# A change to a kernel

A Trainium2 kernel in raw Bass. Each change is traced through the code before it is run; then its result is given, and at the end why.

## The inputs

From the reference program:

~~~python
D_MODEL = 1024
BATCH = 1
SEQ = 256
DEPTH = 2
GRID_W = 64
CTX_LEN = 256
N_MIXERS = 4
D_FF = -(-8 * D_MODEL // (3 * 256)) * 256
DEEPNORM_ALPHA = (2 * DEPTH) ** 0.25
DEEPNORM_BETA = (8 * DEPTH) ** -0.25
LN_EPS = 1e-5
RMS_EPS = 1e-6
ROPE_BASE = 10000.0
CHUNK = 64
NEG_INF = -1e30
RET_HEADS = 4
RET_DK = D_MODEL // RET_HEADS
RET_DV = 2 * RET_DK
NA_HEADS = 16
NA_DH = D_MODEL // NA_HEADS
NA_WIN_ROWS = 8
NA_WIN_COLS = 16
NA_QBLOCK_W = 16
NA_BAND_W = NA_QBLOCK_W + NA_WIN_COLS
MLA_HEADS = 16
MLA_NOPE = 64
MLA_ROPE = 32
MLA_V = 64
MLA_Q_LORA = 512
MLA_KV_LORA = 256
MLA_QBLOCK = 128
HG_EXPAND = 128
HG_HEADS = D_MODEL // HG_EXPAND
HG_DI = D_MODEL // HG_HEADS
HG_FDIM = HG_HEADS * HG_EXPAND
DN_HEADS = 8
DN_HEAD_DIM = 128
DN_WIDTH = DN_HEADS * DN_HEAD_DIM
DN_CONV = 4
DN_CHUNK = 64
DA_HEADS = 12
DA_HEAD_DIM = 64
DA_WIDTH = DA_HEADS * DA_HEAD_DIM
DA_PATTERNS = ((128, 1), (512, 4), (2048, 16))
DA_BLOCK = 128
ALIBI_MAX_EXP = 8.0
D_FF_2 = 2816
N_ADA = 9
def setup_inputs(seed=0):
    out = dict(first_inputs(seed))
    for name, value in second_inputs(seed + 1).items():
        if name != "x":
            out[name + "_2"] = value
    return out
def setup_inputs(seed=0):
    import zlib
    import numpy as np
    out = dict(_drawn_inputs(seed))
    spreads = {}
    factors = {'ada_b': 5.332,
     'ln_g': 2.697,
     'na_rpb': 8.0,
     'ln_ffn1_2': 8.0,
     'ln_mix_2': 8.0,
     'ln_ffn2_2': 8.0,
     'a_log_2': 2.702,
     'dn_norm_2': 8.0,
     'final_norm_2': 2.832}
    for name, (base, spread) in spreads.items():
        noise = np.random.default_rng([zlib.crc32(name.encode()), seed]).standard_normal(out[name].shape)
        drawn = base * np.exp(spread * noise) if base else spread * noise
        out[name] = __import__('jax').numpy.asarray(drawn.astype(out[name].dtype))
    for name, factor in factors.items():
        out[name] = (out[name] * factor).astype(out[name].dtype)
    return out
~~~

## The kernel

This version passes the check below. Parts that the changes do not touch are left out, as marked.

~~~python
from contextlib import ExitStack, contextmanager
import numpy as np
import concourse.bass as bass
from concourse import mybir
F32 = mybir.dt.float32
F32R = mybir.dt.float32r
ALU = mybir.AluOpType
ACT = mybir.ActivationFunctionType
AX = mybir.AxisListType
P = 128
T = 256
D = 1024
KD = D // P
# ... lines 14 to 17 left out
RMS_EPS = 1e-6
RING = 4
# ... lines 20 to 23 left out
NA_H, NA_COLS, GRID = 16, 31, 64
DN_H = 8
DA_H, DA_DH = 12, 64
DA_W = DA_H * DA_DH
HALF = P // 2
NLEV = 7
TRI = 3 * P
IN_Z, IN_BA = 3 * D, 4 * D
IN_DA = IN_BA + 2 * DN_H
# ... lines 33 to 36 left out
    ident = np.eye(P)
    ones = np.ones((P, P))
# ... lines 39 to 41 left out
    rows, cols = (t // GRID).astype(np.float32), (t % GRID).astype(np.float32)
# ... lines 43 to 66 left out
    slope = np.broadcast_to(-(2.0 ** (-8.0 * np.arange(1, DA_H + 1) / DA_H))[None, :], (P, DA_H))
    block2 = np.concatenate([dd, lnc, gt, le, incl, strict] + lev + [slope], 1)
    return [np.ascontiguousarray(x, dtype=np.float32) for x in (first, block1, block2)]
class Program:
    def __init__(self, nc, counted):
# ... lines 72 to 80 left out
        for engine in ("pe", "dve", "act", "pool"):
            self.sem("done_" + engine, engine)
            self.last[engine] = ("done_" + engine,)
            self.sem("settled_" + engine)
        self.sem("settled_sp")
    def sem(self, name, owner=None):
        self.sems[name] = self.nc.alloc_semaphore(name)
        self.base[name] = 0
        self.owner[name] = owner
        return name
    def at(self, name):
        v = self.base[name]
        for label, var in self.loops:
            k = self.counted.get((label, name), 0)
            if k:
                v = var * k + v
        return (name, v)
    def now(self, engine):
        return [self.at(name) for name in self.last[engine]]
    def wait(self, engine, *values):
        for v in values:
            if v is not None and not (isinstance(v[1], int) and v[1] <= 0):
                self.eng[engine].wait_ge(self.sems[v[0]], v[1])
    def up(self, ins, name, n=1):
        ins.then_inc(self.sems[name], n)
        self.base[name] += n
        if self.owner[name]:
            self.last[self.owner[name]] = (name,)
        return self.at(name)
# ... lines 110 to 116 left out
    def fence(self):
        now = {e: self.now(e) for e in self.last}
        for e in now:
            self.wait(e, *[v for o in now for v in now[o]])
# ... lines 121 to 124 left out
        before = dict(self.base)
# ... lines 126 to 140 left out
def build(nc, a, out, slopes, upto=99):
    p = Program(nc, slopes)
    V, S, G, TE, SY = nc.vector, nc.scalar, nc.gpsimd, nc.tensor, nc.sync
    fixed = ExitStack()
    def sb(stack, name, shape, dt=F32):
        return stack.enter_context(nc.sbuf_tensor(name, shape, dt))
# ... lines 147 to 153 left out
    sq = sb(fixed, "squares", [P, KD, T])
    table0 = sb(fixed, "ident_ones", [P, 2 * P])
    ident, ones = table0[:, 0:P], table0[:, P:2 * P]
# ... lines 157 to 161 left out
    stat = [sb(fixed, f"stat{i}", [P, 2 * T]) for i in range(3)]
    small = sb(fixed, "small", [P, 64])
# ... lines 164 to 166 left out
    banks = [nc.alloc_psum_tensor(f"bank{i}", [P, 512], F32) for i in range(8)]
    GB = [[banks[0], banks[1]], [banks[2], banks[3]]]
    AB = banks[4:8]
    arrived = [p.sem(f"weights_arrived{i}") for i in range(RING)]
    slot_read = [p.sem(f"slot_read{i}", "dve") for i in range(RING)]
    used = [p.sem(f"weights_used{i}", "pe") for i in range(2)]
    evac = [p.sem(f"evacuated{i}", "dve") for i in range(2)]
    vecs = p.sem("vectors_arrived")
    st = {"slot": 0, "pair": 0, "set": 0, "staged": [], "side": []}
    def load(parts):
        s = st["slot"]
        st["slot"] = (s + 1) % RING
        p.wait("sp", p.at(slot_read[s]))
# ... lines 180 to 191 left out
        hi, lo, src = w_hi[b][:, 0:n], w_lo[b][:, 0:n], raw[s][:, 0:n]
        t = act(hi, src, ACT.Copy, after=[p.at(arrived[s]), p.at(used[b])])
        dve(V.tensor_tensor, lo, src, hi.bitcast(F32), ALU.subtract, after=[t], also=slot_read[s])
        st["staged"].append((s, b, parts[0].shape[1]))
    def slab(compute, evacuate, keep_set=False):
# ... lines 197 to 200 left out
        p.wait("pe", p.at(slot_read[s]), p.at(evac[i]))
# ... lines 202 to 209 left out
    def wview(b, kc, c):
        return [x[b][:, 0:kc * c].rearrange("p (k c) -> p k c", k=kc) for x in (w_hi, w_lo)]
    def passes(out_, l, r, first, last):
        TE.matmul(out_, l[0], r[0], start=first, stop=False)
        TE.matmul(out_, l[0], r[1], start=False, stop=False)
        return TE.matmul(out_, l[1], r[0], start=False, stop=last)
    def feature_major(out_, w, c0, act_, toks, kc=KD, k0=0, first=True, last=True):
        for k in range(kc):
            m = passes(out_, [x[:, k, c0:c0 + P] for x in w], [x[:, k0 + k, toks] for x in act_],
                       first and k == 0, last and k == kc - 1)
        return m
    def token_major(out_, w, c0, c1, act_, tok0, kc=KD):
        for k in range(kc):
            m = passes(out_, [x[:, k, tok0:tok0 + P] for x in act_], [x[:, k, c0:c1] for x in w],
                       k == 0, k == kc - 1)
        return m
    def stream(n, parts, one, m=RING, side=None):
        turns = (n - 1) // m
# ... lines 228 to 243 left out
    def wv(ap):
        return ap.rearrange("(k p) n -> p k n", p=P)
    def cols(v, c0, n):
        return v[:, :, bass.ds(c0, n)]
# ... lines 248 to 254 left out
    side_acc = sb(b1, "side_sums", [P, 2 * SIDE1])
# ... lines 256 to 275 left out
    x_in = p.sem("tokens_arrived")
    for g, srcs in enumerate(groups):
        r0 = 0
        for s_ in srcs:
            vector_load(rows[r0:r0 + s_.shape[0], g, :], s_)
            r0 += s_.shape[0]
    for half, src in enumerate((a["x"], a["ctx"])):
        p.up(SY.dma_start(tok[:, half, :, :], src[0].rearrange("(a p) n -> p a n", p=P)), x_in, 16)
    p.wait("pe", p.at(vecs))
# ... lines 285 to 291 left out
    for e in ("dve", "act"):
        p.wait(e, p.at(vecs))
    def ada_first(wk, dst, bias):
        with ExitStack() as f:
            row = sb(f, "modulation_rows", [2, 6 * D])
            def one(n):
# ... lines 298 to 301 left out
                p.wait("pe", p.at(arrived[s]), p.at(slot_read[(s - 2) % RING]))
# ... lines 303 to 313 left out
                m = TE.transpose(AB[0][:, 2 * n:2 * n + 2], row[:, n * P:(n + 1) * P], ident[0:2, 0:2])
            t = p.up(m, "done_pe")
            dve(V.tensor_tensor, dst, AB[0][:, 0:12 * KD].rearrange("p (n v) -> p n v", v=2),
                bias.unsqueeze(2).broadcast_to([P, 6 * KD, 2]), ALU.add, after=[t])
            p.fence()
    side_in = [p.sem(f"side_arrived{i}") for i in range(2)]
    side_read = [p.sem(f"side_read{i}", "dve") for i in range(2)]
    def side_steps(wk, c0, width, vec_cols):
        def step(k):
            i = k % 2
            buf = side_w[i][:, 0:width]
            p.wait("sp", p.at(side_read[i]))
            p.up(SY.dma_start(buf, wk[:, k, bass.ds(c0, width)]), side_in[i], 16)
            p.wait("dve", p.at(side_in[i]), *p.now("dve"), *p.now("pe") if k == 0 else [])
            for n, v in enumerate(vec_cols):
                acc, c = side_acc[:, n * width:(n + 1) * width], cact[:, v + k:v + k + 1]
                also = side_read[i] if n == len(vec_cols) - 1 else None
                if k == 0:
                    dve(V.tensor_scalar, acc, buf, c, None, ALU.mult, also=also)
                else:
                    dve(V.scalar_tensor_tensor, acc, buf, c, acc, ALU.mult, ALU.add, also=also)
        return [lambda k=k: step(k) for k in range(KD)]
    def side_finish(width, dst, bias):
        n = width // P
        p.wait("pe", *p.now("dve"))
        for v in range(len(dst)):
            for c in range(n):
                m = TE.matmul(AB[3][:, v * n + c:v * n + c + 1], side_acc[:, v * width + c * P:v * width + (c + 1) * P], ones[:, 0:1],
                              start=True, stop=True)
        t = p.up(m, "done_pe")
        for v, d_ in enumerate(dst):
            dve(V.tensor_tensor, d_, AB[3][:, v * n:(v + 1) * n], bias, ALU.add, after=[t])
    def column_sums(bank, src, n, width):
        for k in range(n):
            m = TE.matmul(bank, ones, src(k), start=k == 0, stop=k == n - 1)
        return p.up(m, "done_pe")
    def rsqrt(dst, src, scale, eps, after):
        t = dve(V.tensor_scalar, dst, src, scale, eps, ALU.mult, ALU.add, after=after)
        t = act(dst, dst, ACT.Sqrt, after=[t])
        return dve(V.reciprocal, dst, dst, after=[t])
    def bc(x, n):
        return x.unsqueeze(1).broadcast_to([P, n, x.shape[1]])
    def layer_norm(hx, gcol, bcol):
        p.wait("pe", *p.now("dve"))
        t = column_sums(AB[0][:, 0:T], lambda k: hx[:, k, :], KD, T)
        t = dve(V.tensor_scalar, stat[0][:, 0:T], AB[0][:, 0:T], 1.0 / D, None, ALU.mult, after=[t])
        for q in range(2):
            x = hx[:, 4 * q:4 * q + 4, :]
            t = dve(V.tensor_tensor, x, x, bc(stat[0][:, 0:T], 4), ALU.subtract, after=[t])
            t2 = act(sq[:, 4 * q:4 * q + 4, :], x, ACT.Square, after=[t], settled=True)
        p.wait("pe", t2)
        t = column_sums(AB[1][:, 0:T], lambda k: sq[:, k, :], KD, T)
        t = rsqrt(stat[1][:, 0:T], AB[1][:, 0:T], 1.0 / D, LN_EPS, [t])
        for q in range(2):
            x = hx[:, 4 * q:4 * q + 4, :]
# ... lines 369 to 376 left out
        return dve(V.tensor_tensor, lo, tmp, hi.bitcast(F32), ALU.subtract, after=[t, th])
    def split(x, hi, lo, after, settled=False):
        th = act(hi, x, ACT.Copy, after=after, settled=settled)
        return dve(V.tensor_tensor, lo, x, hi.bitcast(F32), ALU.subtract, after=[th])
    def feed_forward(gate_up, w_down, act_, out_one, side=None):
        with ExitStack() as f:
# ... lines 383 to 385 left out
            def up_one(i):
# ... lines 387 to 389 left out
                def compute(_, bank, __):
                    for c in range(2):
                        m = feature_major(bank[0][:, c * T:(c + 1) * T], w, c * P, act_, slice(0, T))
                    return m
                def evacuate(bank, t, raised):
                    t1 = act(gate[q][:, :], bank[0][:, 0:T], ACT.Silu, after=[t])
                    t2 = dve(V.tensor_tensor, prod[q][:, :], gate[q][:, :], bank[0][:, T:2 * T], ALU.mult,
                             after=[t1], also=raised)
                    hi, lo = (x[:, bass.ds(i, 1), :].rearrange("p a t -> p (a t)") for x in mid)
                    split(prod[q][:, :], hi, lo, [t2], settled=True)
                slab(compute, evacuate)
            stream(KF, lambda i: [cols(g_, i * P, P) for g_ in gate_up], up_one, m=2 * RING if side else RING,
                   side=side)
# ... lines 403 to 405 left out
            def parts(i, j):
                return [cols(wd[j % 2], i * 2 * P + (j // 2) * P, P)]
            def four(i, nxt):
                for j in range(4):
# ... lines 410 to 414 left out
                    def compute(_, bank, __):
                        return feature_major(bank[0][:, (j // 2) * T:(j // 2 + 1) * T], w, 0, mid, slice(0, T),
                                             kc=HK, k0=(j % 2) * HK, first=j % 2 == 0, last=j % 2 == 1)
                    def evacuate(bank, t, raised):
                        out_one(i * 2, bank[0][:, 0:T], t, None)
                        out_one(i * 2 + 1, bank[0][:, T:2 * T], t, raised)
# ... lines 421 to 425 left out
            if side:
                for i in range(KD // 2):
                    if i % 2 == 0:
                        finish = side(2 + i // 2)
# ... lines 430 to 437 left out
    def nm():
        names[0] += 1
        return f"tmp{names[0]}"
    cosT, sinT, dist, colwin = t1tab[:, 0:T], t1tab[:, T:2 * T], t1tab[:, 2 * T:4 * T], t1tab[:, 4 * T:4 * T + GRID]
    tab_t = p.up(SY.dma_start(t1tab[:, :], a["table1"]), p.sem("table1_arrived"), 16)
    pad_d = nc.dram_tensor("rpb_padded", [NA_H, 7, 2 * GRID], F32)
    exp_d = nc.dram_tensor("rpb_expanded", [GRID, NA_H * 7, GRID], F32)
    bias_sem = p.sem("bias_tables")
# ... lines 446 to 451 left out
    t = p.up(G.dma_start(pad_d[:, :, :].rearrange("h j c -> (h j) c"), pad[:, :]), bias_sem, 16)
    p.wait("pool", t)
    with p.loop(GRID) as c:
        p.up(G.dma_start(exp_d[bass.ds(c, 1), :, :].rearrange("o r c -> (o r) c"),
                         pad_d[:, :, bass.ds(GRID - 1 - c, GRID)].rearrange("h j c -> (h j) c")), bias_sem, 16)
    bias_t = p.at(bias_sem)
    p.wait("pe", p.at(x_in))
    for half in range(2):
        for tt in range(2):
# ... lines 461 to 471 left out
    def tail(layer, half, w13, w2, side=None):
# ... lines 473 to 502 left out
        for half in range(2):
# ... lines 504 to 511 left out
    with ExitStack() as f:
        am = [sb(f, nm(), [P, KD, 2 * T], F32R) for _ in range(2)]
# ... lines 514 to 524 left out
        wi = wv(a["ret_w_in"])
        with p.loop(RET_H) as hd:
# ... lines 527 to 535 left out
            with ExitStack() as g1:
# ... lines 537 to 539 left out
                for which, dst in enumerate((q, k_)):
# ... lines 541 to 544 left out
                    def compute(_, bank, __):
                        for c in range(2):
                            m = feature_major(bank[c][:, :], w, c * P, am, slice(0, 2 * T))
                        return m
                    def evacuate(bank, t, raised):
# ... lines 550 to 552 left out
                        A, B = tmp[0], tmp[1]
# ... lines 554 to 567 left out
                    def compute(_, bank, __):
                        for tt in range(4):
                            m = token_major(bank[tt // 2][:, (tt % 2) * T:(tt % 2 + 1) * T], w, 0, T, am, tt * P)
                        return m
                    def evacuate(bank, t, raised):
                        for c in range(2):
                            dve(V.tensor_copy, v[:, 2 * c:2 * c + 2, j * T:(j + 1) * T],
                                bank[c][:, :].rearrange("p (a n) -> p a n", a=2), after=[t],
                                also=raised if c else None)
# ... lines 577 to 581 left out
                A, B = tmp[0][:, :], tmp[1][:, :]
# ... lines 583 to 613 left out
                for c in range(4):
# ... lines 615 to 620 left out
                    t1 = dve(V.tensor_copy, o[:, c, :], AB[c][:, :], after=[t])
# ... lines 622 to 626 left out
            with ExitStack() as g2:
# ... lines 628 to 630 left out
                for j in range(2):
                    stage([cols(wi, hd * RET_DV + (4 * D + T), T)] if j == 0 else [cols(wo_h, 0, T)])
                    w = wview(st["staged"][0][1], KD, T)
                    def compute(_, bank, __):
                        for c in range(2):
                            m = feature_major(bank[c][:, :], w, c * P, am, slice(0, 2 * T))
                        return m
                    def evacuate(bank, t, raised):
                        for c in range(2):
                            A = tmp[c][:, :]
                            n = 2 * j + c
                            t1 = act(A, bank[c][:, :], ACT.Silu, after=[t, *p.now("dve")])
                            t1 = dve(V.tensor_tensor, A, A, o[:, n, :], ALU.mult, after=[t1],
                                     also=raised if c else None)
                            split(A, z[0][:, n, :], z[1][:, n, :], [t1])
                    slab(compute, evacuate)
                for j in range(4):
# ... lines 648 to 651 left out
                    def compute(_, bank, __):
                        for c in range(2):
                            m = feature_major(bank[c][:, :], w, c * P, z, slice(0, 2 * T), kc=4)
                        return m
                    def evacuate(bank, t, raised):
                        for c in range(2):
                            yc = y[:, 2 * j + c, :]
                            dve(V.tensor_tensor, yc, yc, bank[c][:, :], ALU.add, after=[t],
                                also=raised if c else None)
# ... lines 661 to 664 left out
        for half in range(2):
# ... lines 666 to 671 left out
    def dump(src):
        with ExitStack() as f:
            rows_out = [sb(f, nm(), [P, D]) for _ in range(2)]
            for tt in range(2):
                for q in range(2):
                    p.wait("pe", *p.now("dve"))
                    for k in range(4):
                        m = TE.transpose(AB[2 * tt + q][:, k * P:(k + 1) * P], src[:, 4 * q + k, tt * P:(tt + 1) * P], ident)
                    t = p.up(m, "done_pe")
                    t = dve(V.tensor_copy, rows_out[tt][:, q * 512:(q + 1) * 512], AB[2 * tt + q][:, :], after=[t])
                p.wait("sp", t)
                p.up(SY.dma_start(out[0, tt * P:(tt + 1) * P, :], rows_out[tt][:, :]), stored, 16)
            p.wait("sp", p.at(stored))
            p.wait("pool", p.at(bias_sem))
    stored = p.sem("stored")
    if upto == 1:
        dump(hb[:, 0, :, :]); return
    SW = 9 * D // 8
    def side2(layer, block):
        assert not st["side"]
        st["side"] = side_steps(wv(a["ada_w_2"][layer]), block * SW, SW, (2 * KD,))
        n = SW // P
        def finish():
# ... lines 695 to 700 stand in the diff
    if upto == 2:
        dump(hb[:, 0, :, :]); return
    with ExitStack() as f:
        am = [sb(f, nm(), [P, KD, 2 * T], F32R) for _ in range(2)]
        tmp = [sb(f, nm(), [P, T]) for _ in range(2)]
        both_modulated(1, am, [x[:, :] for x in tmp])
# ... lines 707 to 732 stand in the diff
                return feature_major(bank[1][:, :], w, P, am, slice(0, 2 * T))
            def evacuate(bank, t, raised):
                t1 = act(k_[:, :], bank[1][:, :], ACT.Copy, after=[t])
# ... lines 736 to 786 stand in the diff
        p.wait("dve", *p.now("dve"))
        p.wait("pe", *p.now("dve"))
        def residual(src, wvw, kc, hx, gate_cols, scale=None):
            def one(i):
                w = wview(st["staged"][0][1], kc, T)
                def compute(_, bank, __):
                    for c in range(2):
                        m = feature_major(bank[0][:, c * T:(c + 1) * T], w, c * P, src, slice(0, T), kc=kc)
                    return m
                def evacuate(bank, t, raised):
                    for c in range(2):
                        n = i * 2 + c
                        dve(V.scalar_tensor_tensor, hx[:, n, :], bank[0][:, c * T:(c + 1) * T],
                            gate_cols[:, n:n + 1], hx[:, n, :], ALU.mult, ALU.add, after=[t],
                            also=raised if c else None)
                slab(compute, evacuate)
            stream(4, lambda i: [cols(wvw, i * T, T)], one)
        residual(oc, wv(a["na_w_out"]), KD, hx, cur[:, 2 * KD:3 * KD])
        p.fence()
    if upto == 3:
        dump(hb[:, 0, :, :]); return
# ... lines 808 to 817 left out
    tab2 = p.up(SY.dma_start(t2tab[:, :], a["table2"]), p.sem("table2_arrived"), 16)
# ... lines 819 to 823 left out
    da_dist, da_lnc, gt_m, le_m, incl, strict = (take(n) for n in (TRI, TRI, P, T, TRI, TRI))
    lev = [take(HALF) for _ in range(NLEV - 1)]
    slope = take(DA_H)
# ... lines 827 to 838 left out
    def rms_scale(hx, dst):
# ... lines 840 to 842 left out
        t = column_sums(AB[0][:, 0:T], lambda k: sq[:, k, :], KD, T)
        return rsqrt(dst, AB[0][:, 0:T], 1.0 / D, RMS_EPS, [t])
    def normed(hx, j, am, tmp):
        t = rms_scale(hx, stat[0][:, 0:T])
        t = dve(V.tensor_tensor, sq[:, :, :], hx, bc(stat[0][:, 0:T], KD), ALU.mult, after=[t, *p.now("pe")])
        for k in range(KD):
            sh, sc = cur[:, 3 * j * KD + k:3 * j * KD + k + 1], cur[:, (3 * j + 1) * KD + k:(3 * j + 1) * KD + k + 1]
            split_affine(sq[:, k, :], sc, sh, am[0][:, k, :], am[1][:, k, :], tmp[k % 2][:, :], [t])
        p.wait("pe", *p.now("dve"))
    def lv(ap, l, pat="l (k p) n -> l p k n"):
        return ap.rearrange(pat, p=P)[bass.ds(l, 1)].rearrange("l p k n -> p (l k) n")
    def macaron(l, j, wg, wu, wd):
        with ExitStack() as f:
            am = [sb(f, nm(), [P, KD, T], F32R) for _ in range(2)]
            tmp = [sb(f, nm(), [P, T]) for _ in range(2)]
            normed(h, j, am, tmp)
            def out_one(c, psum, t, raised):
                hc = h[:, bass.ds(c, 1), :].rearrange("p a t -> p (a t)")
                g_ = small[:, 0:1]
                t0 = dve(V.tensor_copy, g_, cur[:, bass.ds(c + (3 * j + 2) * KD, 1)], after=[*p.now("dve")])
# ... lines 863 to 868 stand in the diff
            tmp = [sb(f, nm(), [P, T]) for _ in range(2)]
            ya = sb(f, "branch_a", [P, KD, T])
            zo = sb(f, "dn_gate_out", [P, DN_H, T])
            beta = sb(f, "beta", [P, 2, DN_H])
            gdec = sb(f, "log_decay", [P, 2, DN_H])
            rk = sb(f, "key_scale", [P, 2, 2, DN_H])
            rqb = sb(f, "query_scale_beta", [P, 2, 2, DN_H])
            normed(h, 1, u, tmp)
            wi = lv(a["w_in_2"], l)
            stage([cols(wi, IN_BA, 2 * DN_H)])
            wba = wview(st["staged"][0][1], KD, 2 * DN_H)
            ba = sb(f, "beta_decay_in", [P, 2, 2 * DN_H])
            def compute(_, bank, __):
                for tt in range(2):
                    m = token_major(bank[0][:, tt * 16:(tt + 1) * 16], wba, 0, 16, u, tt * P)
                return m
            def evacuate(bank, t, raised):
                dve(V.tensor_copy, ba[:, :, :].rearrange("p a n -> p (a n)"), bank[0][:, 0:32], after=[t], also=raised)
            slab(compute, evacuate)
            act(beta[:, :, :], ba[:, :, 0:DN_H], ACT.Sigmoid, after=[*p.now("dve")])
# ... lines 889 to 908 left out
            with ExitStack() as f2:
                vb = sb(f2, "dn_v_beta", [P, DN_H, 2, P])
                MT = sb(f2, "dn_m_t", [P, DN_H, TRI])
                Aqk = sb(f2, "dn_qk", [P, DN_H, TRI])
                with ExitStack() as f3:
                    qa = sb(f3, "dn_q", [P, DN_H, T])
                    ka = sb(f3, "dn_k", [P, DN_H, T])
                    with ExitStack() as f4:
# ... lines 917 to 922 left out
                        with p.loop(DN_H) as hd:
# ... lines 924 to 926 left out
                            for j in range(2):
                                w = wview(st["staged"][0][1], KD, T)
                                def compute(_, bank, __):
                                    for c in range(2):
                                        m = feature_major(bank[0][:, c * T:(c + 1) * T], w, c * P, u, slice(0, T))
                                    return m
                                def evacuate(bank, t, raised):
# ... lines 934 to 936 left out
                                    else:
                                        t1 = act(zo[:, bass.ds(hd, 1), :].rearrange("p a t -> p (a t)"),
# ... lines 939 to 974 left out
                    with ExitStack() as f4:
                        G0 = sb(f4, "decay_steps", [P, TRI])
                        E = sb(f4, "decay_exp", [P, TRI])
# ... lines 978 to 1016 left out
                with ExitStack() as f3:
# ... lines 1018 to 1020 left out
                    Y = [sb(f3, nm(), [P, DN_H, HALF]) for _ in range(2)]
# ... lines 1022 to 1041 left out
                    for j in range(1, NLEV - 1):
# ... lines 1043 to 1049 left out
                        for tt in range(2):
                            p.wait("pe", ty[tt])
                            t1 = each_tile(AB[2 * tt + 1], lambda i, r_: XTc[r_, tt, i, :], lambda i, r_: Y[tt][r_, i, :])
# ... lines 1053 to 1079 left out
                    for gi in range(2):
# ... lines 1081 to 1105 left out
                        for i in range(2):
                            s2_ = sq[:, 2 * i:2 * i + 2, :].rearrange("p a t -> p (a t)")
                            t1 = act(s2_, AB[2 + i][:, :], ACT.Square, after=[t])
                            p.wait("pe", t1)
                            m = TE.matmul(AB[i][:, :], ones, s2_, start=True, stop=True)
                            t1 = p.up(m, "done_pe")
                            t1 = rsqrt(stat[i][:, :], AB[i][:, :], 1.0 / P, RMS_EPS, [t1])
                            t1 = dve(V.scalar_tensor_tensor, stat[i][:, :], AB[2 + i][:, :], dnn_now[:, 0:1], stat[i][:, :],
                                     ALU.mult, ALU.mult, after=[t1])
                            zz = fl(zo[:, h0 + 2 * i:h0 + 2 * i + 2, :])
                            dve(V.tensor_tensor, zz, zz, stat[i][:, :], ALU.mult, after=[t1])
                        p.fence()
            def project(src, wvw, kc, dst):
                def one(i):
                    w = wview(st["staged"][0][1], kc, T)
                    def compute(_, bank, __):
                        for c in range(2):
                            m = feature_major(bank[0][:, c * T:(c + 1) * T], w, c * P, src, slice(0, T), kc=kc)
                        return m
                    def evacuate(bank, t, raised):
                        dve(V.tensor_copy, dst[:, 2 * i:2 * i + 2, :].rearrange("p a t -> p (a t)"), bank[0][:, :],
                            after=[t], also=raised)
                    slab(compute, evacuate)
                stream(4, lambda i: [cols(wvw, i * T, T)], one)
            with ExitStack() as f2:
                os_ = [sb(f2, nm(), [P, KD, T], F32R) for _ in range(2)]
                for k in range(KD):
                    t = split(zo[:, k, :], os_[0][:, k, :], os_[1][:, k, :], [*p.now("dve")])
                p.wait("pe", t)
                project(os_, lv(a["w_a_2"], l), KD, ya)
# ... lines 1136 to 1149 stand in the diff
                    def compute(_, bank, __):
                        for tt in range(2):
                            m = token_major(bank[0][:, tt * T:(tt + 1) * T], w, 0, T, u, tt * P)
                        return m
                    def evacuate(bank, t, raised):
                        dve(V.tensor_copy, v[:, :, i * T:(i + 1) * T], bank[0][:, :].rearrange("p (a n) -> p a n", a=2),
# ... lines 1156 to 1214 stand in the diff
                mg = [sb(f2, nm(), [P, KD, T], F32R) for _ in range(2)]
                sg = [sb(f2, nm(), [P, 2 * T]) for _ in range(2)]
                mt_ = [sb(f2, nm(), [P, T]) for _ in range(2)]
                def one(i):
                    q_ = st["set"]
                    w = wview(st["staged"][0][1], KD, T)
                    def compute(_, bank, __):
                        for c in range(2):
                            m = feature_major(bank[0][:, c * T:(c + 1) * T], w, c * P, u, slice(0, T))
                        return m
                    def evacuate(bank, t, raised):
                        s_ = sg[q_]
                        t1 = act(s_[:, :], bank[0][:, :], ACT.Sigmoid, after=[t])
                        dve(V.tensor_tensor, mt_[q_][:, :], s_[:, 0:T], ya[:, i, :], ALU.mult, after=[t1], also=raised)
                        t1 = dve(V.tensor_tensor, s_[:, T:2 * T], s_[:, T:2 * T], yb[:, i, :], ALU.mult)
                        t1 = dve(V.tensor_tensor, mt_[q_][:, :], mt_[q_][:, :], s_[:, T:2 * T], ALU.add, after=[t1])
                        split(mt_[q_][:, :], mg[0][:, i, :], mg[1][:, i, :], [t1])
                    slab(compute, evacuate)
                stream(KD, lambda i: [cols(wi, i * P + IN_GATE, P), cols(wi, i * P + (IN_GATE + D), P)], one)
                p.wait("pe", *p.now("dve"))
                wo = lv(a["w_o_2"], l)
                def two(i):
                    w = wview(st["staged"][0][1], KD, T)
                    def compute(_, bank, __):
                        for c in range(2):
                            m = feature_major(bank[0][:, c * T:(c + 1) * T], w, c * P, mg, slice(0, T))
                        return m
                    def evacuate(bank, t, raised):
                        for c in range(2):
                            n = 2 * i + c
                            dve(V.scalar_tensor_tensor, h[:, n, :], bank[0][:, c * T:(c + 1) * T],
                                cur[:, 5 * KD + n:5 * KD + n + 1], h[:, n, :], ALU.mult, ALU.add, after=[t],
                                also=raised if c else None)
# ... lines 1248 to 1292 left out
    for _ in range(2):
# ... lines 1294 to 1297 left out
~~~

## The check

Each version is built for the chip and then run in the instruction-level simulator with its race detector on. The run must end, and the outputs must be finite and agree with the reference within bounds. A version can fail by a data race, a semaphore race, a deadlock, NaN or inf, wrong values, a read of memory that it has not written, or a refusal by the build. The simulator fills memory that was never written with NaN and refuses most reads of bytes that still belong to an earlier tile.

## Change 1, to the kernel above

~~~diff
--- before.py
+++ after.py
@@ -695,6 +695,72 @@
             assert not st["side"]
             side_finish(SW, [mods2[:, layer, bass.ds(block * n, n)]], par[:, 2 + layer, bass.ds(block * n, n)])
         return finish
+    def side2_of(layer):
+        return lambda block: side2(layer, block)
+    def attention(pairs, parts, project, bias_of, bias_done, scores, chunks, probs, transposed, value_pair, values, dst,
+                  side=None):
+        def one_pair(n, even, ahead, further):
+            if even:
+                st["slot"] = slot0
+            finish = side(n) if side else None
+            p.wait("pe", p.at(evac[st["set"] ^ 1]), p.at(bias_done))
+            tS = [p.up(scores(AB[i], i // 2, i % 2), "done_pe") for i in range(4)]
+            if ahead:
+                bias_of(n + 1, [tS[3]])
+            if further:
+                stage(parts(n + 2))
+            dst_v, src_v = value_pair(n)
+            dve(V.tensor_copy, dst_v, src_v, after=[tS[0]])
+            sums = lambda i: small[:, 24 + i:25 + i]
+            tE = []
+            for i in range(4):
+                w_ = chunks(i % 2) * P
+                nmx = small[:, 20 + i:21 + i]
+                t = dve(V.tensor_reduce, nmx, AB[i][:, 0:w_], axis=AX.X, op=ALU.max, negate=True, after=[tS[i]])
+                tE.append(act(probs[i][:, 0:w_], AB[i][:, 0:w_], ACT.Exp, bias=nmx, accum_out=sums(i), after=[t]))
+                if i and st["side"]:
+                    st["side"].pop(0)()
+            tN = []
+            for i in range(4):
+                w_ = chunks(i % 2) * P
+                t = dve(V.reciprocal, sums(i), sums(i), after=[tE[i]])
+                tN.append(dve(V.tensor_scalar, probs[i][:, 0:w_], probs[i][:, 0:w_], sums(i), None, ALU.mult, after=[t]))
+            if ahead:
+                project(n + 1)
+            tT = []
+            for i in range(4):
+                p.wait("pe", tN[i])
+                for s_ in range(chunks(i % 2)):
+                    m = TE.transpose(AB[i][:, s_ * P:(s_ + 1) * P], probs[i][:, s_ * P:(s_ + 1) * P], ident)
+                t = p.up(m, "done_pe")
+                d_, s_ = transposed(i // 2, i % 2, AB[i])
+                tT.append(act(d_, s_, ACT.Copy, after=[t]) if i % 2 else dve(V.tensor_copy, d_, s_, after=[t]))
+                if st["side"]:
+                    st["side"].pop(0)()
+            bank = GB[st["set"] ^ 1][0][:, T:2 * T]
+            for e in range(2):
+                p.wait("pe", *tT[2 * e:2 * e + 2], p.at(evac[st["set"] ^ 1]))
+                m = values(bank, e)
+            t = p.up(m, "done_pe")
+            ob = stat[0][:, 0:T]
+            t = dve(V.tensor_copy, ob, bank, after=[t, *p.now("act")])
+            hi, lo = (x[:, bass.ds(n, 1), :].rearrange("p a t -> p (a t)") for x in dst)
+            split(ob, hi, lo, [t], settled=True)
+            if finish:
+                while st["side"]:
+                    st["side"].pop(0)()
+                finish()
+        bias_of(0, p.now("pe"))
+        slot0 = st["slot"]
+        stage(parts(0))
+        stage(parts(1))
+        project(0)
+        turns = pairs // 2 - 1
+        with p.loop(turns) as i:
+            for e in range(2):
+                one_pair(i * 2 + e, e == 0, True, True)
+        for e in range(2):
+            one_pair(2 * turns + e, e == 0, e == 0, False)
     with p.loop(2) as half:
         modulation_of(0, half)
         tail(0, half, a["ffn_w13"][0], a["ffn_w2"][0], lambda q: side2(0, half * 4 + q))
@@ -707,26 +773,37 @@
         oc = [sb(f, nm(), [P, KD, T], F32R) for _ in range(2)]
         q = sb(f, nm(), [P, T])
         k_ = sb(f, nm(), [P, 2 * T])
-        v = sb(f, nm(), [P, 4, P])
+        v = sb(f, "na_v", [P, 4, D])
+        vp = sb(f, "na_v_pair", [P, 4, P])
         U = sb(f, "na_bias", [P, 2, 6, GRID])
-        pr = [sb(f, nm(), [P, 2 * T]) for _ in range(4)]
-        PT = sb(f, "na_probs_t", [P, 2, 4, T])
-        ob = sb(f, nm(), [P, T])
+        probs = [sq[:, 2 * i:2 * i + 2, :].rearrange("p a t -> p (a t)") for i in range(4)]
+        PT = h.rearrange("p (e s) t -> p e s t", e=2)
+        wq = wv(a["na_w_qkv"])
+        def values(i):
+            w = wview(st["staged"][0][1], KD, T)
+            def compute(_, bank, __):
+                for tt in range(4):
+                    m = token_major(bank[tt // 2][:, (tt % 2) * T:(tt % 2 + 1) * T], w, 0, T, am, tt * P)
+                return m
+            def evacuate(bank, t, raised):
+                for c in range(2):
+                    dve(V.tensor_copy, v[:, 2 * c:2 * c + 2, bass.ds(i * T, T)],
+                        bank[c][:, :].rearrange("p (a n) -> p a n", a=2), after=[t], also=raised if c else None)
+            slab(compute, evacuate)
+        stream(4, lambda i: [cols(wq, i * T + 2 * D, T)], values)
         u_sem = p.sem("na_bias_arrived")
+        u_done = p.sem("na_bias_ready", "pool")
         p.wait("pool", bias_t)
         ex = exp_d[:, :, :].rearrange("c (g e j) k -> g c e j k", g=NA_H // 2, e=2)
-        wq = wv(a["na_w_qkv"])
-        with p.loop(NA_H // 2) as hp:
-            finish = side2(1, hp)
+        def na_bias(n, free):
+            p.wait("pool", *free)
             for half in range(2):
                 for e in range(2):
-                    src = ex[bass.ds(hp, 1), :, e, 1 - half:7 - half, :].rearrange("g c j k -> c (g j) k")
+                    src = ex[bass.ds(n, 1), :, e, 1 - half:7 - half, :].rearrange("g c j k -> c (g j) k")
                     p.up(G.dma_start(U[half * GRID:(half + 1) * GRID, e, :, :], src), u_sem, 16)
-            tu = pool(G.tensor_tensor, out=U[:, :, :, :].rearrange("p e j k -> p (e j) k"),
-                      in0=U[:, :, :, :].rearrange("p e j k -> p (e j) k"), in1=bc(colwin, 12), op=ALU.add,
-                      after=[p.at(u_sem), tab_t])
-            stage([cols(wq, hp * P, P), cols(wq, hp * P + D, P)])
-            stage([cols(wq, hp * P + 2 * D, P)])
+            u = U[:, :, :, :].rearrange("p e j k -> p (e j) k")
+            pool(G.tensor_tensor, out=u, in0=u, in1=bc(colwin, 12), op=ALU.add, after=[p.at(u_sem), tab_t], also=u_done)
+        def na_project(n):
             w = wview(st["staged"][0][1], KD, T)
             def compute(_, bank, __):
                 feature_major(bank[0][:, 0:T], w, 0, am, slice(0, T))
@@ -736,51 +813,21 @@
                 dve(V.tensor_scalar, q[:, :], bank[0][:, 0:T], (D // NA_H) ** -0.5, None, ALU.mult, after=[t, t1],
                     also=raised)
             slab(compute, evacuate)
-            w2_ = wview(st["staged"][0][1], KD, P)
-            def compute(_, bank, __):
-                for tt in range(4):
-                    m = token_major(bank[0][:, tt * P:(tt + 1) * P], w2_, 0, P, am, tt * P)
-                return m
-            def evacuate(bank, t, raised):
-                dve(V.tensor_copy, v[:, :, :].rearrange("p a n -> p (a n)"), bank[0][:, :], after=[t], also=raised)
-            slab(compute, evacuate)
-            p.wait("pe", *p.now("dve"), *p.now("act"), tu)
-            tS = []
-            for e in range(2):
-                r_ = slice(e * GRID, e * GRID + GRID)
-                for tt in range(2):
-                    bank = AB[2 * e + tt]
-                    TE.matmul(bank[:, :], q[r_, tt * P:(tt + 1) * P], k_[r_, :], start=True, stop=False)
-                    jj = 2 - 2 * tt
-                    m = TE.matmul(bank[:, 0:T], ident, U[:, e, jj:jj + 4, :].rearrange("p j k -> p (j k)"),
-                                  start=False, stop=True)
-                    tS.append(p.up(m, "done_pe"))
-            for i in range(4):
-                bank, nmx, sm = AB[i], small[:, 20 + i:21 + i], small[:, 24 + i:25 + i]
-                t = dve(V.tensor_reduce, nmx, bank[:, :], axis=AX.X, op=ALU.max, negate=True, after=[tS[i]])
-                t = act(pr[i][:, :], bank[:, :], ACT.Exp, bias=nmx, accum_out=sm, after=[t])
-                t = dve(V.reciprocal, sm, sm, after=[t])
-                t = dve(V.tensor_scalar, pr[i][:, :], pr[i][:, :], sm, None, ALU.mult, after=[t])
-                p.wait("pe", t)
-                for s_ in range(4):
-                    m = TE.transpose(bank[:, s_ * P:(s_ + 1) * P], pr[i][:, s_ * P:(s_ + 1) * P], ident)
-                t = p.up(m, "done_pe")
-                e, tt = i // 2, i % 2
-                dve(V.tensor_copy, PT[:, e, :, tt * P:(tt + 1) * P], bank[:, :].rearrange("p (s t) -> p s t", s=4),
-                    after=[t])
-            p.wait("pe", *p.now("dve"))
-            for e in range(2):
-                r_ = slice(e * GRID, e * GRID + GRID)
-                for s_ in range(4):
-                    m = TE.matmul(AB[0][r_, 0:T], v[:, s_, r_], PT[:, e, s_, :], start=s_ == 0, stop=s_ == 3)
-            t = p.up(m, "done_pe")
-            t = dve(V.tensor_copy, ob[:, :], AB[0][:, 0:T], after=[t])
-            hi, lo = (x[:, bass.ds(hp, 1), :].rearrange("p a t -> p (a t)") for x in oc)
-            split(ob[:, :], hi, lo, [t], settled=True)
-            while st["side"]:
-                st["side"].pop(0)()
-            finish()
-            p.fence()
+        def na_scores(bank, e, tt):
+            r_, jj = slice(e * GRID, e * GRID + GRID), 2 - 2 * tt
+            TE.matmul(bank[:, :], q[r_, tt * P:(tt + 1) * P], k_[r_, :], start=True, stop=False)
+            return TE.matmul(bank[:, 0:T], ident, U[:, e, jj:jj + 4, :].rearrange("p j k -> p (j k)"),
+                             start=False, stop=True)
+        def na_transposed(e, tt, bank):
+            return PT[:, e, :, tt * P:(tt + 1) * P], bank[:, :].rearrange("p (s t) -> p s t", s=4)
+        def na_values(bank, e):
+            r_ = slice(e * GRID, e * GRID + GRID)
+            for s_ in range(4):
+                m = TE.matmul(bank[r_, 0:T], vp[:, s_, r_], PT[:, e, s_, :], start=s_ == 0, stop=s_ == 3)
+            return m
+        attention(NA_H // 2, lambda n: [cols(wq, n * P, P), cols(wq, n * P + D, P)], na_project, na_bias, u_done,
+                  na_scores, lambda tt: 4, probs, na_transposed,
+                  lambda n: (vp[:, :, :], v[:, :, bass.ds(n * P, P)]), na_values, oc, side2_of(1))
         hx = hb[:, 0, :, :]
         modulation_of(1, 0)
         dve(V.tensor_scalar, hx, hx, ALPHA, None, ALU.mult, after=[*p.now("dve")])
@@ -863,6 +910,8 @@
                 dve(V.scalar_tensor_tensor, hc, psum, g_, hc, ALU.mult, ALU.add, after=[t, t0], also=raised)
             feed_forward([lv(wg, l), lv(wu, l)], lv(wd, l), am, out_one)
             p.fence()
+    KB = DA_W // P
+    da_done = p.sem("da_bias_ready", "dve")
     def mixer(l):
         with ExitStack() as f:
             u = [sb(f, nm(), [P, KD, T], F32R) for _ in range(2)]
@@ -1136,14 +1185,13 @@
                 p.fence()
             yb = zo
             with ExitStack() as f2:
-                KB = DA_W // P
                 ob = [sb(f2, nm(), [P, KB, T], F32R) for _ in range(2)]
                 v = sb(f2, "da_v", [P, 2, DA_W])
+                vp = sb(f2, "da_v_pair", [P, 2, P])
                 qk = sb(f2, "da_qk", [P, 2, T])
                 bias = sb(f2, "da_bias", [P, 2, TRI])
-                pr = [sb(f2, nm(), [P, T]) for _ in range(4)]
+                probs = [sb(f2, nm(), [P, T]) for _ in range(4)]
                 PT = sb(f2, "da_probs_t", [P, 2, TRI])
-                of = sb(f2, nm(), [P, T])
                 sl = sb(f2, "slopes_now", [P, 2])
                 def one(i):
                     w = wview(st["staged"][0][1], KD, T)
@@ -1156,59 +1204,36 @@
                             after=[t], also=raised)
                     slab(compute, evacuate)
                 stream(3, lambda i: [cols(wi, i * T + (IN_DA + 2 * DA_W), T)], one)
-                p.fence()
-                with p.loop(KB) as hp:
-                    stage([cols(wi, hp * P + IN_DA, P), cols(wi, hp * P + (IN_DA + DA_W), P)])
+                def da_bias(n, free):
+                    t = dve(V.tensor_copy, sl[:, :], slope[:, bass.ds(n * 2, 2)], after=[*p.now("dve")])
+                    for e in range(2):
+                        dve(V.scalar_tensor_tensor, bias[:, e, :], da_dist, sl[:, e:e + 1], da_lnc, ALU.mult, ALU.add,
+                            after=[t, *free], also=da_done)
+                def da_project(n):
                     w = wview(st["staged"][0][1], KD, T)
                     def compute(_, bank, __):
                         for c in range(2):
-                            m = feature_major(bank[0][:, c * T:(c + 1) * T], w, c * P, u, slice(0, T))
+                            m = feature_major(bank[c][:, 0:T], w, c * P, u, slice(0, T))
                         return m
                     def evacuate(bank, t, raised):
-                        dve(V.tensor_scalar, qk[:, 0, :], bank[0][:, 0:T], DA_DH ** -0.5, None, ALU.mult, after=[t])
-                        dve(V.tensor_copy, qk[:, 1, :], bank[0][:, T:2 * T], also=raised)
+                        t1 = act(qk[:, 1, :], bank[1][:, 0:T], ACT.Copy, after=[t])
+                        dve(V.tensor_scalar, qk[:, 0, :], bank[0][:, 0:T], DA_DH ** -0.5, None, ALU.mult, after=[t, t1],
+                            also=raised)
                     slab(compute, evacuate)
-                    t = dve(V.tensor_copy, sl[:, :], slope[:, bass.ds(hp * 2, 2)])
-                    for e in range(2):
-                        t1 = dve(V.scalar_tensor_tensor, bias[:, e, :], da_dist, sl[:, e:e + 1], da_lnc, ALU.mult, ALU.add,
-                                 after=[t])
-                    p.wait("pe", t1)
-                    vp = sq[:, 0:1, :].rearrange("p a t -> p (a t)").rearrange("p (a n) -> p a n", a=2)
-                    t = dve(V.tensor_copy, vp, v[:, :, bass.ds(hp * P, P)], after=[*p.now("pe")])
-                    tS = []
-                    for e in range(2):
-                        r_ = slice(e * DA_DH, (e + 1) * DA_DH)
-                        for tt in range(2):
-                            bank, n = AB[2 * e + tt], (tt + 1) * P
-                            TE.matmul(bank[:, 0:n], qk[r_, 0, tt * P:(tt + 1) * P], qk[r_, 1, 0:n], start=True, stop=False)
-                            m = TE.matmul(bank[:, 0:n], ident, bias[:, e, tt * P:tt * P + n], start=False, stop=True)
-                            tS.append(p.up(m, "done_pe"))
-                    for i in range(4):
-                        e, tt = i // 2, i % 2
-                        n = (tt + 1) * P
-                        bank, nmx, sm = AB[i], small[:, 20 + i:21 + i], small[:, 24 + i:25 + i]
-                        t = dve(V.tensor_reduce, nmx, bank[:, 0:n], axis=AX.X, op=ALU.max, negate=True, after=[tS[i]])
-                        t = act(pr[i][:, 0:n], bank[:, 0:n], ACT.Exp, bias=nmx, accum_out=sm, after=[t])
-                        t = dve(V.reciprocal, sm, sm, after=[t])
-                        t = dve(V.tensor_scalar, pr[i][:, 0:n], pr[i][:, 0:n], sm, None, ALU.mult, after=[t])
-                        p.wait("pe", t)
-                        for s_ in range(tt + 1):
-                            m = TE.transpose(bank[:, s_ * P:(s_ + 1) * P], pr[i][:, s_ * P:(s_ + 1) * P], ident)
-                        t = p.up(m, "done_pe")
-                        if tt == 0:
-                            dve(V.tensor_copy, PT[:, e, 0:P], bank[:, 0:P], after=[t])
-                        else:
-                            dve(V.tensor_copy, PT[:, e, P:TRI], bank[:, 0:T], after=[t])
-                    p.wait("pe", *p.now("dve"))
-                    for e in range(2):
-                        r_ = slice(e * DA_DH, (e + 1) * DA_DH)
-                        TE.matmul(AB[0][r_, 0:T], vp[:, 0, r_], PT[:, e, 0:T], start=True, stop=False)
-                        m = TE.matmul(AB[0][r_, P:T], vp[:, 1, r_], PT[:, e, T:TRI], start=False, stop=True)
-                    t = p.up(m, "done_pe")
-                    t = dve(V.tensor_copy, of[:, :], AB[0][:, 0:T], after=[t])
-                    hi, lo = (x[:, bass.ds(hp, 1), :].rearrange("p a t -> p (a t)") for x in ob)
-                    split(of[:, :], hi, lo, [t], settled=True)
-                    p.fence()
+                def da_scores(bank, e, tt):
+                    r_, n = slice(e * DA_DH, (e + 1) * DA_DH), (tt + 1) * P
+                    TE.matmul(bank[:, 0:n], qk[r_, 0, tt * P:(tt + 1) * P], qk[r_, 1, 0:n], start=True, stop=False)
+                    return TE.matmul(bank[:, 0:n], ident, bias[:, e, tt * P:tt * P + n], start=False, stop=True)
+                def da_transposed(e, tt, bank):
+                    return (PT[:, e, P:TRI], bank[:, 0:T]) if tt else (PT[:, e, 0:P], bank[:, 0:P])
+                def da_values(bank, e):
+                    r_ = slice(e * DA_DH, (e + 1) * DA_DH)
+                    TE.matmul(bank[r_, 0:T], vp[:, 0, r_], PT[:, e, 0:T], start=True, stop=False)
+                    return TE.matmul(bank[r_, P:T], vp[:, 1, r_], PT[:, e, T:TRI], start=False, stop=True)
+                attention(KB, lambda n: [cols(wi, n * P + IN_DA, P), cols(wi, n * P + (IN_DA + DA_W), P)], da_project,
+                          da_bias, da_done, da_scores, lambda tt: tt + 1, probs, da_transposed,
+                          lambda n: (vp[:, :, :], v[:, :, bass.ds(n * P, P)]), da_values, ob)
+                p.wait("pe", *p.now("dve"))
                 project(ob, lv(a["w_b_2"], l), KB, yb)
                 p.fence()
             with ExitStack() as f2:
~~~

### Trace

1. Diff in order.
 - Hunk 1 adds `side2_of` and `attention`: a software pipeline over AB[0..3], GB, `small` columns 20 to 27, `stat[0]`, semaphores `evac`, `bias_done` and `done_*`, and the weight slots, with a loop of `pairs // 2 - 1` trips.
 - Hunk 2 (NA): `v` becomes [P,4,D], `vp` is new, `probs` are views of `sq`, `PT` is a view of `h`; `values` streams all of V first; `na_bias` runs on Pool and raises `u_done`.
 - Hunk 3 (NA): the old loop body and its closing `p.fence()` go; callbacks replace them.
 - Hunk 4 adds `KB` and `da_done`.
 - Hunks 5 and 6 (DA): `vp`, `probs` and callbacks; both fences around and in the loop go.

2. Space. NA gains 16384 − 2048 for `v` and 2048 for `vp`, and loses 8192 (`pr`), 8192 (`PT`) and 1024 (`ob`) per partition: net −1024 bytes. DA gains 1024 (`vp`) and loses 1024 (`of`). Space closes.

3. Slots and sets. `slot0` is taken before `stage(parts(0))`; pairs 0 and 1 take slots s0 and s0+1. At n=0 the slot is reset to s0 for pair 2, at n=1 s0+1 serves pair 3, and so on. `stage` precedes `project(n + 1)`, whose `staged[0]` is pair n+1. Each body holds two projections, so `st["set"]` returns to its starting value. NA: 8 pairs, 3 trips plus 2 peeled; DA: 6 pairs, 2 trips plus 2. At n=7, `further` and `ahead` are false. The counts agree.

4. Could pair n+1's q and k overwrite operands still being read? `project(n + 1)` is queued on PE after pair n's scores, and its evacuations wait for its matmul. The Trainium skill states that MATMULs start and complete in program order, so the scores are done. The next scores wait on `p.at(evac[st["set"] ^ 1])`, the set just projected; the DVE q write that raises it follows `t1`, the ACT k write. Ordered.

5. `U`: `na_bias(n+1)` waits `tS[3]`, the last reader of the old bias; scores then wait `bias_done`. In DA, `bias` is written `after=[t, *free]` with the same `tS[3]`, and `da_done` is raised by both writes; `p.at` takes the second. These close.

6. `vp` is copied `after=[tS[0]]`, later on PE than the previous pair's value matmuls. `v` was written by the stream; the PE wait for `evac` of the later projection covers those earlier DVE writes, and `tS[0]` carries it back. The values matmuls read `vp` after `tT[0]`, a DVE copy queued behind the `vp` copy.

7. `probs[i]`: Exp follows the reduction, which follows `tS[i]`, behind the previous transposes on PE. Transposes wait `tN[i]`, which follows `tE[i]`, so AB[i] has been read before it is overwritten. `sums(i)` and `nmx` have the same chain. `PT` copies follow transposes that lie behind the previous values matmuls. Whether `h` holds live data here lies in left-out lines; not guessed.

8. Values bank: `GB[st["set"] ^ 1][0][:, T:2 * T]`. PE waits `evac` of that set, so q's read of columns 0:T in the same bank is over. The following project uses the other set; the one after that comes behind the next pair's `tT` waits, so the `ob` copy is over. The two heads write rows 0–63 and 64–127, separate quadrants. Closed.

9. Side work in NA. `side(n)` gives eight steps (KD = 8). Three pop in the Exp loop (i = 1, 2, 3), four in the transpose loop, and any still left in `while st["side"]`. Then `finish()` calls `side_finish` with n = 1152/128 = 9: PE waits `p.now("dve")`, writes nine columns of AB[3], raises `done_pe`, and DVE runs `dve(V.tensor_tensor, d_, AB[3][:, v * n:(v + 1) * n], bias, ALU.add, after=[t])`. Before that, is ACT's `tT[3]` read of AB[3] over? `p.wait("pe", *tT[2 * e:2 * e + 2], ...)` at e=1 includes it. Yes.

10. After: who holds PE back from AB[3] until that DVE add has read it? Trace n=0 to n=1, both within one loop body, so no back edge is involved. Pair 1's PE stream begins `p.wait("pe", p.at(evac[st["set"] ^ 1]), p.at(bias_done))`. That `evac` value was raised by `project(1)`'s q write, queued on DVE before pair 0's transposed copies, long before the add. `bias_done` was raised by Pool after pair 0's `tS[3]`, also unconnected to the add. Next come `scores(AB[0])`, `AB[1]`, `AB[2]` and `AB[3]`: for i=3 the matmul `TE.matmul(bank[:, :], ...)` writes all 512 columns of AB[3], including 0:9. `na_scores` contains no wait. `side2` for block 1 makes closures, and its first step runs after these scores.

11. Does another wait cover it? The old body ended with `finish()` then `p.fence()`, which made PE wait on every engine's last value, the add included; it also had `p.wait("pe", *p.now("dve"), *p.now("act"), tu)` before scores. Both are gone. `used` and `slot_read` waits in `slab` come with `project(n+2)`, after the scores. The wait inside `side_finish` is placed before its own matmuls, so it precedes the add. Nothing orders the DVE read of AB[3] before the PE write. Six score matmuls stand between, which is elapsed time and not a semaphore. The Trainium skill says engines are independent and that PE writing a bank × quadrant while VectorE reads it is a collision.

12. `side_acc`: the next block's step 0 waits `p.now("pe")`, so the old matmul reads are done. `mods2` gets distinct columns per block. DA passes no `side`, so AB[3] has no extra reader there; its `p.wait("pe", *p.now("dve"))` after the last pair covers `project(ob, ...)`.

13. Weighing: slots, projections, bias, probabilities and value banks are closed by semaphores. The open place is AB[3] between `side_finish`'s DVE add in pair n and pair n+1's scores, present from the first NA pair. Values may still come out right on many schedules, but a race detector has no edge to find. Forecast: a data race on PSUM bank AB[3].

Verdict before the run: it fails with a data race (chance of passing: 14 in 100).

### Result

The version failed with a data race.

~~~text
PsumBankConflict: PSUM bank conflict (core 0): DVE READ(bank7) and the earlier PE WRITE(bank7) both use PSUM bank 7, partitions 0-31, and nothing orders them: the earlier instruction is PE instruction #6287 and engine DVE is only synchronized with PE instructions through #6279.
Prior Instruction I-6663 :  PE Matmult out=[dt.float32@bank7_set:[[512, 128], [1, 256]]] in=[dt.float32@na_bias_set+384:[[768, 128], [1, 256]], dt.float32@ident_ones_set:[[256, 128], [1, 128]]] start_tensor_calc=False stop_tensor_calc=True tile_size=(128, 128) tile_position=(0, 0)  update:S[done_pe]++1
Current Instruction I-6637 : DVE TensorTensor out=[dt.float32@modulation_2_set:R[DVE_tmp_6650][[144, 128], [1, 9]]] in=[dt.float32@bank7_set:[[512, 128], [1, 9]], dt.float32@vectors_set:R[DVE_tmp_6644][[768, 128], [1, 9]]] op=AluOpType.add  update:S[done_dve]++1
~~~

## Trying a fix

Steps 9 to 11 already found this. Bank 7 is AB[3]; I-6637 is the nine-column add in `side_finish`. PE #6287, I-6663, is the fourth score pair's bias matmul. DVE is synchronized through #6279, eight matmuls earlier. The repair must make PE await that add in `attention`, where the fence went.

~~~diff
--- before.py
+++ after.py
@@ -751,4 +751,5 @@
                     st["side"].pop(0)()
                 finish()
+                p.wait("pe", *p.now("dve"))
         bias_of(0, p.now("pe"))
         slot0 = st["slot"]
~~~

The new wait counts the add that reads AB[3] and stands on PE before the next pair's scores, in the loop, over its back edge and in the peeled pairs. The matmuls the add needs are already queued, so no cycle arises; no semaphore count or space changes. DA passes no `side` and stays unchanged. The remaining risk is a hidden second fault, most likely around `h` reused as `PT` or the left-out helpers. Chance of passing: 80 in 100.

The patched version passed the check.

The passing run confirms that ordering the next scores behind the add removes the AB[3] conflict and that no second fault shows; the patched version was not run on a chip. The patch cures the fault. Its price is an overlap: in NA, PE holds the scores of AB[0] to AB[2] too, although only those of AB[3] needed the add. The projection ahead and all of DA keep the change's order.

## Why change 1 failed

The deciding rule is in the message and in the Trainium skill's PSUM page alike: two engines on one PSUM bank and quadrant need a semaphore between them. In the kernel before change 1, `p.fence()` after `finish()` gave it. A chip would be exposed too: a collision raises an error and spoils reads, or the add takes scores as modulation sums. How often either would happen was not measured.

The trace in hindsight. Steps 10 and 11 decided it: neither PE wait depends on the add, and the removed fence had covered it.

Step 11 is false in "`used` and `slot_read` waits in `slab`": the printed PE wait in `slab` names `slot_read[s]` and `evac[i]`, while `used[b]` is waited on by ACT in the staging line. The conclusion stands, because `stage` and `project(n + 2)` both come after the scores.

Step 3 rests on left-out parts of `slab` for the set toggle and the `staged` order, and step 7 left `h` open. The failing message settled neither; the patched version passed with both as the change has them, so neither is a fault under this check.

To carry over. When a loop-end fence is removed to pipeline iterations, list each engine's last access to every PSUM bank and quadrant in the old body, helpers included. For each one, find the semaphore wait, or the chain of waits and queue order, by which the next iteration's first access from another engine comes after it. A wait that covers only an earlier instruction, such as the matmul that the reader itself waited for, is not enough.
